# The convolution-history output is folded into the final-norm stage of the kernel

A Trainium2 kernel in raw Bass, reviewed for correctness before it was run.

## The reference

~~~python
import math
import jax, jax.numpy as jnp
from jax import lax
import numpy as np
D_MODEL = 1024
BATCH = 1
SEQ = 1024
DEPTH = 1
DEC_BATCH = 8
DEC_SEQ = 8
PAST_LEN = 4096
PAGE_SIZE = 128
A_HEADS = 6
A_HEAD_DIM = 64
A_WIDTH = A_HEADS * A_HEAD_DIM
DECAY_LORA = 64
ICLR_LORA = 64
GATE_LORA = 128
A_COLS = 3 * A_WIDTH + DECAY_LORA + ICLR_LORA + GATE_LORA
B_HEADS = 6
B_NOPE_DIM = 64
B_ROPE_DIM = 32
B_V_DIM = 64
B_WIDTH = B_HEADS * B_V_DIM
KV_RANK = 256
ROPE_BASE = 10000.0
B_COLS = B_HEADS * (B_NOPE_DIM + B_ROPE_DIM) + KV_RANK + B_ROPE_DIM
Q_BLOCK = 128
C_GROUPS = 4
C_GROUP_DIM = 64
C_WIDTH = C_GROUPS * C_GROUP_DIM
POOL_WINDOWS = (2, 4, 8, 16)
POOL_PREFIX = 15
IN_COLS = A_COLS + B_COLS + C_WIDTH
D_FF = 2816
CONV_WIDTH = 3
NORM_EPS = 1e-6
GN_EPS = A_HEAD_DIM * 1e-5
kernel_name = 'hymba_rwkv7_mla_pool_convglu_step'
def rmsnorm(x, g):
    xf = x.astype(jnp.float32)
    y = xf * lax.rsqrt(jnp.mean(xf * xf, axis=-1, keepdims=True) + NORM_EPS)
    return (y * g.astype(jnp.float32)).astype(x.dtype)
def rope_tables(pos):
    inv = ROPE_BASE ** (-jnp.arange(0, B_ROPE_DIM, 2, dtype=jnp.float32) / B_ROPE_DIM)
    ang = pos.astype(jnp.float32)[:, None] * inv[None, :]
    return jnp.cos(ang), jnp.sin(ang)
def apply_rope(x, cos, sin):
    xf = x.astype(jnp.float32)
    h = xf.shape[-1] // 2
    x1, x2 = xf[..., :h], xf[..., h:]
    return jnp.concatenate([x1 * cos - x2 * sin, x1 * sin + x2 * cos], axis=-1).astype(x.dtype)
def rwkv7_mix(pa, shift_prev, wkv_prev, p):
    Bn, T, _ = pa.shape
    prev = jnp.concatenate([shift_prev[:, None].astype(pa.dtype), pa[:, :-1]], axis=1)
    s = (pa + (prev - pa) * p['mu_shift']).astype(jnp.float32)
    o1, o2, o3 = A_WIDTH, 2 * A_WIDTH, 3 * A_WIDTH
    o4 = o3 + DECAY_LORA
    o5 = o4 + ICLR_LORA
    r, k, v = s[..., :o1], s[..., o1:o2], s[..., o2:o3]
    wd, ad, gd = s[..., o3:o4], s[..., o4:o5], s[..., o5:]
    w_log = -jax.nn.softplus(-(p['decay_w0'] + jnp.tanh(wd) @ p['decay_w2'])) - 0.5
    decay = jnp.exp(-jnp.exp(w_log))
    a = jax.nn.sigmoid(p['iclr_a0'] + ad @ p['iclr_a2'])
    g = jax.nn.sigmoid(gd) @ p['gate_g2']
    hd = lambda t: t.reshape(Bn, T, A_HEADS, A_HEAD_DIM)
    kk = hd(k * p['k_k'])
    kk = kk * lax.rsqrt(jnp.maximum(jnp.sum(kk * kk, axis=-1, keepdims=True), 1e-24))
    k = k * (1.0 + (a - 1.0) * p['k_a'])
    rh, kh, vh, wh, ah = hd(r), hd(k), hd(v), hd(decay), hd(a)
    xs = tuple(jnp.moveaxis(t, 1, 0) for t in (rh, wh, kh, vh, -kk, kk * ah))
    def step(S, inp):
        r_t, w_t, k_t, v_t, a_t, b_t = inp
        sa = jnp.einsum('bhij,bhj->bhi', S, a_t)
        S = S * w_t[:, :, None, :] + sa[..., None] * b_t[:, :, None, :] + v_t[..., None] * k_t[:, :, None, :]
        return S, jnp.einsum('bhij,bhj->bhi', S, r_t)
    S_T, ys = lax.scan(step, wkv_prev.astype(jnp.float32), xs)
    y = jnp.moveaxis(ys, 0, 1)
    mu = jnp.mean(y, axis=-1, keepdims=True)
    var = jnp.mean(jnp.square(y - mu), axis=-1, keepdims=True)
    y = ((y - mu) * lax.rsqrt(var + GN_EPS)).reshape(Bn, T, A_WIDTH) * p['lnx_w'] + p['lnx_b']
    bonus = (jnp.sum(rh * kh * p['r_k'], axis=-1, keepdims=True) * vh).reshape(Bn, T, A_WIDTH)
    out = (y + bonus) * g
    return out.astype(pa.dtype), pa[:, -1], S_T
def mla_mix(pb, pos, past, p):
    Bn, T, _ = pb.shape
    qn_end = B_HEADS * B_NOPE_DIM
    qr_end = qn_end + B_HEADS * B_ROPE_DIM
    c_end = qr_end + KV_RANK
    q_nope = pb[..., :qn_end].reshape(Bn, T, B_HEADS, B_NOPE_DIM)
    q_rope = pb[..., qn_end:qr_end].reshape(Bn, T, B_HEADS, B_ROPE_DIM)
    ckv = rmsnorm(pb[..., qr_end:c_end], p['kv_norm_g'])
    cos, sin = rope_tables(pos)
    q_rope = apply_rope(q_rope, cos[:, None], sin[:, None])
    kr = apply_rope(pb[..., c_end:], cos, sin)
    q_lat = jnp.einsum('bthd,chd->bthc', q_nope, p['w_uk'])
    scale = (B_NOPE_DIM + B_ROPE_DIM) ** -0.5
    f32 = jnp.float32
    if past is None:
        nb = T // Q_BLOCK
        blocks = lambda t: jnp.moveaxis(t.reshape((Bn, nb, Q_BLOCK) + t.shape[2:]), 1, 0)
        def attend(blk):
            ql, qr, qp = blk
            sc = (jnp.einsum('bqhc,bkc->bhqk', ql, ckv, preferred_element_type=f32)
                  + jnp.einsum('bqhr,bkr->bhqk', qr, kr, preferred_element_type=f32)) * scale
            sc = jnp.where(pos[None, :] <= qp[:, None], sc, -jnp.inf)
            pr = jax.nn.softmax(sc, axis=-1)
            return jnp.einsum('bhqk,bkc->bqhc', pr, ckv.astype(f32))
        o = lax.map(attend, (blocks(q_lat), blocks(q_rope), pos.reshape(nb, Q_BLOCK)))
        o_lat = jnp.moveaxis(o, 0, 1).reshape(Bn, T, B_HEADS, KV_RANK)
    else:
        ckv_past, kr_past = past
        L = ckv_past.shape[1]
        s_past = (jnp.einsum('bqhc,blc->bhql', q_lat, ckv_past, preferred_element_type=f32)
                  + jnp.einsum('bqhr,blr->bhql', q_rope, kr_past, preferred_element_type=f32)) * scale
        s_new = (jnp.einsum('bqhc,bkc->bhqk', q_lat, ckv, preferred_element_type=f32)
                 + jnp.einsum('bqhr,bkr->bhqk', q_rope, kr, preferred_element_type=f32)) * scale
        s_new = jnp.where(pos[None, :] <= pos[:, None], s_new, -jnp.inf)
        pr = jax.nn.softmax(jnp.concatenate([s_past, s_new], axis=-1), axis=-1)
        o_lat = (jnp.einsum('bhql,blc->bqhc', pr[..., :L], ckv_past.astype(f32))
                 + jnp.einsum('bhqk,bkc->bqhc', pr[..., L:], ckv.astype(f32)))
    out = jnp.einsum('bthc,chd->bthd', o_lat, p['w_uv']).reshape(Bn, T, B_WIDTH)
    return out.astype(pb.dtype), ckv, kr
def pool_mix(pc, pool_prev, pos, p):
    Bn, T, _ = pc.shape
    u = jnp.concatenate([pool_prev.astype(pc.dtype), pc], axis=1)
    uf = u.astype(jnp.float32)
    cs = jnp.concatenate([jnp.zeros((Bn, 1, C_WIDTH), jnp.float32), jnp.cumsum(uf, axis=1)], axis=1)
    end = cs[:, POOL_PREFIX + 1:]
    groups = []
    for gi, w in enumerate(POOL_WINDOWS):
        sl = slice(gi * C_GROUP_DIM, (gi + 1) * C_GROUP_DIM)
        start = cs[:, POOL_PREFIX + 1 - w:POOL_PREFIX + 1 - w + T, sl]
        cnt = jnp.minimum(pos + 1, w).astype(jnp.float32)[None, :, None]
        groups.append((end[..., sl] - start) / cnt - uf[:, POOL_PREFIX:, sl])
    d = jnp.stack(groups, axis=2)
    y = jnp.einsum('btgc,gcd->btgd', d, p['pool_w']).reshape(Bn, T, C_WIDTH) * p['pool_scale']
    return y.astype(pc.dtype), u[:, -POOL_PREFIX:]
def conv_ffn(xn, conv_prev, p):
    Bn, T, _ = xn.shape
    h = xn @ p['w_up']
    up, gate = h[..., :D_FF], h[..., D_FF:]
    gx = jnp.concatenate([conv_prev.astype(h.dtype), gate], axis=1)
    gc = p['conv_b'] + p['conv_w'][0] * gx[:, 0:T]
    for j in range(1, CONV_WIDTH):
        gc = gc + p['conv_w'][j] * gx[:, j:j + T]
    hh = jax.nn.silu(gc) * up
    return hh @ p['w_down'], gx[:, T:]
def decoder_layer(x, pos, shift_prev, wkv_prev, pool_prev, conv_prev, mla_past, p):
    xn = rmsnorm(x, p['g_mix'])
    proj = xn @ p['w_in']
    pa = proj[..., :A_COLS]
    pb = proj[..., A_COLS:A_COLS + B_COLS]
    pc = proj[..., A_COLS + B_COLS:]
    ya, shift_new, wkv_new = rwkv7_mix(pa, shift_prev, wkv_prev, p)
    yb, ckv_new, kr_new = mla_mix(pb, pos, mla_past, p)
    yc, pool_new = pool_mix(pc, pool_prev, pos, p)
    x = x + jnp.concatenate([ya, yb, yc], axis=-1) @ p['w_out']
    yf, conv_new = conv_ffn(rmsnorm(x, p['g_ffn']), conv_prev, p)
    x = x + yf
    return x, (ckv_new, kr_new, wkv_new, shift_new, pool_new, conv_new)
def stack_layers(outs, i):
    return jnp.stack([o[i] for o in outs], axis=0)
def setup_inputs(seed: int = 0) -> dict:
    key = jax.random.key(seed)
    ks = jax.random.split(key, 40)
    f32 = jnp.float32
    nrm = lambda k, shape, sc: jax.random.normal(k, shape, f32) * sc
    n_pages = PAST_LEN // PAGE_SIZE
    n_pool = (DEC_BATCH * n_pages * 5) // 4
    page_table = jax.random.permutation(ks[4], n_pool)[:DEC_BATCH * n_pages].reshape(DEC_BATCH, n_pages).astype(jnp.int32)
    return {
        'x_prompt': nrm(ks[0], (BATCH, SEQ, D_MODEL), 1.0),
        'x_sample': nrm(ks[1], (DEC_BATCH, DEC_SEQ, D_MODEL), 1.0),
        'cache_kv_latent': nrm(ks[2], (DEPTH, n_pool, PAGE_SIZE, KV_RANK), 1.0),
        'cache_k_rope': nrm(ks[3], (DEPTH, n_pool, PAGE_SIZE, B_ROPE_DIM), 1.0),
        'page_table': page_table,
        'state_wkv': nrm(ks[5], (DEPTH, DEC_BATCH, A_HEADS, A_HEAD_DIM, A_HEAD_DIM), 0.5),
        'state_shift': nrm(ks[6], (DEPTH, DEC_BATCH, A_COLS), 1.0),
        'state_pool': nrm(ks[7], (DEPTH, DEC_BATCH, POOL_PREFIX, C_WIDTH), 1.0),
        'state_conv': nrm(ks[8], (DEPTH, DEC_BATCH, CONV_WIDTH - 1, D_FF), 1.0),
        'norm_mix_g': 1.0 + nrm(ks[9], (DEPTH, D_MODEL), 0.05),
        'w_in': nrm(ks[10], (DEPTH, D_MODEL, IN_COLS), D_MODEL ** -0.5),
        'mu_shift': jax.random.uniform(ks[11], (DEPTH, A_COLS), f32),
        'decay_w0': -2.0 + nrm(ks[12], (DEPTH, A_WIDTH), 0.5),
        'decay_w2': nrm(ks[13], (DEPTH, DECAY_LORA, A_WIDTH), DECAY_LORA ** -0.5),
        'iclr_a0': nrm(ks[14], (DEPTH, A_WIDTH), 0.1),
        'iclr_a2': nrm(ks[15], (DEPTH, ICLR_LORA, A_WIDTH), ICLR_LORA ** -0.5),
        'gate_g2': nrm(ks[16], (DEPTH, GATE_LORA, A_WIDTH), GATE_LORA ** -0.5),
        'k_k': 0.85 + nrm(ks[17], (DEPTH, A_WIDTH), 0.05),
        'k_a': 1.0 + nrm(ks[18], (DEPTH, A_WIDTH), 0.05),
        'r_k': nrm(ks[19], (DEPTH, A_HEADS, A_HEAD_DIM), 0.1),
        'lnx_w': 1.0 + nrm(ks[20], (DEPTH, A_WIDTH), 0.05),
        'lnx_b': nrm(ks[21], (DEPTH, A_WIDTH), 0.02),
        'kv_norm_g': 1.0 + nrm(ks[22], (DEPTH, KV_RANK), 0.05),
        'w_uk': nrm(ks[23], (DEPTH, KV_RANK, B_HEADS, B_NOPE_DIM), KV_RANK ** -0.5),
        'w_uv': nrm(ks[24], (DEPTH, KV_RANK, B_HEADS, B_V_DIM), KV_RANK ** -0.5),
        'pool_w': nrm(ks[25], (DEPTH, C_GROUPS, C_GROUP_DIM, C_GROUP_DIM), C_GROUP_DIM ** -0.5),
        'pool_scale': 1.0 + nrm(ks[26], (DEPTH, C_WIDTH), 0.1),
        'w_out': nrm(ks[27], (DEPTH, D_MODEL, D_MODEL), D_MODEL ** -0.5),
        'norm_ffn_g': 1.0 + nrm(ks[28], (DEPTH, D_MODEL), 0.05),
        'w_up': nrm(ks[29], (DEPTH, D_MODEL, 2 * D_FF), D_MODEL ** -0.5),
        'conv_w': nrm(ks[30], (DEPTH, CONV_WIDTH, D_FF), CONV_WIDTH ** -0.5),
        'conv_b': nrm(ks[31], (DEPTH, D_FF), 0.02),
        'w_down': nrm(ks[32], (DEPTH, D_FF, D_MODEL), D_FF ** -0.5),
        'norm_final_g': 1.0 + nrm(ks[33], (D_MODEL,), 0.05),
    }
def reference(x_prompt, x_sample, cache_kv_latent, cache_k_rope, page_table, state_wkv, state_shift,
              state_pool, state_conv, norm_mix_g, w_in, mu_shift, decay_w0, decay_w2, iclr_a0, iclr_a2,
              gate_g2, k_k, k_a, r_k, lnx_w, lnx_b, kv_norm_g, w_uk, w_uv, pool_w, pool_scale, w_out,
              norm_ffn_g, w_up, conv_w, conv_b, w_down, norm_final_g):
    Bp, Tp, _ = x_prompt.shape
    Bs, Ts, _ = x_sample.shape
    past_len = page_table.shape[1] * PAGE_SIZE
    pos_p = jnp.arange(Tp, dtype=jnp.int32)
    pos_s = past_len + jnp.arange(Ts, dtype=jnp.int32)
    dt = x_prompt.dtype
    zero_shift = jnp.zeros((Bp, A_COLS), dt)
    zero_wkv = jnp.zeros((Bp, A_HEADS, A_HEAD_DIM, A_HEAD_DIM), jnp.float32)
    zero_pool = jnp.zeros((Bp, POOL_PREFIX, C_WIDTH), dt)
    zero_conv = jnp.zeros((Bp, CONV_WIDTH - 1, D_FF), dt)
    xp, xs = x_prompt, x_sample
    outs_p, outs_s = [], []
    for l in range(DEPTH):
        p = dict(g_mix=norm_mix_g[l], w_in=w_in[l], mu_shift=mu_shift[l], decay_w0=decay_w0[l],
                 decay_w2=decay_w2[l], iclr_a0=iclr_a0[l], iclr_a2=iclr_a2[l], gate_g2=gate_g2[l],
                 k_k=k_k[l], k_a=k_a[l], r_k=r_k[l], lnx_w=lnx_w[l], lnx_b=lnx_b[l],
                 kv_norm_g=kv_norm_g[l], w_uk=w_uk[l], w_uv=w_uv[l], pool_w=pool_w[l],
                 pool_scale=pool_scale[l], w_out=w_out[l], g_ffn=norm_ffn_g[l], w_up=w_up[l],
                 conv_w=conv_w[l], conv_b=conv_b[l], w_down=w_down[l])
        xp, st_p = decoder_layer(xp, pos_p, zero_shift, zero_wkv, zero_pool, zero_conv, None, p)
        ckv_past = cache_kv_latent[l][page_table].reshape(Bs, past_len, KV_RANK)
        kr_past = cache_k_rope[l][page_table].reshape(Bs, past_len, B_ROPE_DIM)
        xs, st_s = decoder_layer(xs, pos_s, state_shift[l], state_wkv[l], state_pool[l], state_conv[l],
                                 (ckv_past, kr_past), p)
        outs_p.append(st_p)
        outs_s.append(st_s)
    y_prompt = rmsnorm(xp, norm_final_g)
    y_sample = rmsnorm(xs, norm_final_g)
    return (y_prompt, y_sample,
            stack_layers(outs_p, 0), stack_layers(outs_p, 1), stack_layers(outs_p, 2),
            stack_layers(outs_p, 3), stack_layers(outs_p, 4), stack_layers(outs_p, 5),
            stack_layers(outs_s, 0), stack_layers(outs_s, 1), stack_layers(outs_s, 2),
            stack_layers(outs_s, 3), stack_layers(outs_s, 4), stack_layers(outs_s, 5))
_drawn_inputs = setup_inputs
def setup_inputs(seed=0):
    import zlib
    import numpy as np
    out = dict(_drawn_inputs(seed))
    spreads = {}
    factors = {'cache_kv_latent': 3.638,
     'cache_k_rope': 6.767,
     'k_k': 3.243,
     'lnx_w': 3.591,
     'lnx_b': 8.0,
     'conv_b': 6.088}
    for name, (base, spread) in spreads.items():
        noise = np.random.default_rng([zlib.crc32(name.encode()), seed]).standard_normal(out[name].shape)
        drawn = base * np.exp(spread * noise) if base else spread * noise
        out[name] = __import__('jax').numpy.asarray(drawn.astype(out[name].dtype))
    for name, factor in factors.items():
        out[name] = (out[name] * factor).astype(out[name].dtype)
    return out
~~~

## The kernel before

This version passed the check below.

Parts that the change does not touch are left out, as marked.

~~~python
from contextlib import ExitStack
import numpy as np
import concourse.bass as bass
from concourse import mybir
ALU = mybir.AluOpType
ACT = mybir.ActivationFunctionType
AX_X = mybir.AxisListType.X
F32 = mybir.dt.float32
F32R = mybir.dt.float32r
I32 = mybir.dt.int32
P = 128
D = 1024
KD = D // P
SEQ = 1024
NB = 8
TS = 8
NS = NB * TS
T = SEQ + NS
TT = (T + P - 1) // P
TPAD = TT * P
NPAGE = 32
PAGE = 128
NPOOL = 320
H = 6
HD = 64
AW = H * HD
A_COLS = 3 * AW + 256
A_TILES = A_COLS // P
RANK = 256
ROPE = 32
CW = 256
PRE = 15
DFF = 2816
FT = DFF // P
EPS = 1e-6
GN_EPS = HD * 1e-5
SCALE = float(HD + ROPE) ** -0.5
CHUNK = 64
DECAY = -float(np.exp(-0.5))
CH = [(0, 384), (384, 384), (768, 320)]
NEG = -1e30
OUT_SHAPES = [(1, SEQ, D), (NB, TS, D), (1, 1, SEQ, RANK), (1, 1, SEQ, ROPE), (1, 1, H, HD, HD), (1, 1, A_COLS),
              (1, 1, PRE, CW), (1, 1, 2, DFF), (1, NB, TS, RANK), (1, NB, TS, ROPE), (1, NB, H, HD, HD),
              (1, NB, A_COLS), (1, NB, PRE, CW), (1, NB, 2, DFF)]
VEC = {}
# ... lines 46 to 48 left out
NVEC = sum(n for _, n in VEC.values())
CONST = {}
# ... lines 51 to 54 left out
NCONST = sum(n for _, n in CONST.values())
def constants():
# ... lines 57 to 85 left out
    pos = np.concatenate([np.arange(SEQ), NPAGE * PAGE + np.tile(np.arange(TS), NB)]).astype(f)
    inv = (f(10000.0) ** (-np.arange(0, ROPE, 2, dtype=f) / f(ROPE))).astype(f)
    ang = (pos[:, None] * inv[None]).astype(f)
    rope = np.stack([np.tile(np.cos(ang).T, (8, 1)), np.tile(np.sin(ang).T, (8, 1))], 1).astype(f)
# ... lines 90 to 103 left out
def build(nc, I, outs, upto="all"):
# ... lines 105 to 107 left out
    with ctx:
        def sb(name, words, dt=F32, parts=P):
            return ctx.enter_context(nc.sbuf_tensor(name, [parts, words], dt))
        stage_sems = []
        def sem(name):
            stage_sems.append(nc.alloc_semaphore(name))
            return stage_sems[-1]
        YR = 6
        s_po, s_wo, s_co = (nc.alloc_semaphore(n) for n in ("pool_shift_out", "states_out", "history_out"))
        s_nat = [nc.alloc_semaphore(f"rows_out{i}") for i in range(2)]
        s_y = [nc.alloc_semaphore(f"final_out{i}") for i in range(YR)]
        s_xo = [nc.alloc_semaphore(f"x_spilled{i}") for i in range(3)]
        w_in_sem, s_w, s_wu = ([nc.alloc_semaphore(f"{n}{i}") for i in range(k)]
                               for n, k in (("w_in_in", 2), ("w_out_in", 2), ("w_ffn_in", 3)))
        def new_stage():
            nc.clear_and_free_semaphores(list(stage_sems))
            stage_sems.clear()
            nc.all_engine_barrier()
        PS = [ctx.enter_context(nc.psum_tensor(f"bank{i}", [P, 512], F32)) for i in range(8)]
        R0 = 0
        RA = R0 + KD * T
        RS = RA + KD * T
        RC = RS + A_TILES * TPAD
        RW = RC + (NCONST + 7) // 8 * 8
        RM = RW + 4 * KD * P
        RK_ = RM + 1632
        WORK = 15296
# ... lines 135 to 149 left out
        spill = nc.dram_tensor("residual_spill", (P, KD, T), F32, kind="Internal").ap()
# ... lines 151 to 196 left out
        XR = A_TILES * TPAD - 3 * D
# ... lines 198 to 200 left out
        STATES_AT = 4
        cw = Carve()
        XS = 4
# ... lines 204 to 220 left out
        with nc.Block() as block:
# ... lines 222 to 329 left out
            def _(pe):
                def turn_states():
                    pe.wait_ge(c_nrm, 2 * STATES_AT)
                    pe.wait_ge(s_vec, 16 * len(VEC))
                    pe.transpose(PS[6][:, 0:NVEC], vrows[0:NVEC, :], ident[0:NVEC, 0:NVEC]).then_inc(t_vec, 1)
                    pe.wait_ge(s_st, 80)
                    pe.wait_ge(c_vec, 1)
# ... lines 337 to 371 left out
        A, B = A_COLS, A_COLS + 864
# ... lines 373 to 382 left out
        LW = PRE + SEQ + NB * (PRE + TS)
        PW = 1 + SEQ + NB * (TS + 1)
# ... lines 385 to 403 left out
        def split_hi(i, m, raw, done, free, per):
            act = nc.scalar
            if i >= 2:
                act.wait_ge(free, per * (i - 1))
            act.copy(wsp[i % 2][0][:, 0:m[0], 0:m[1]], raw[:, 0:m[0], 0:m[1]]).then_inc(done, 1)
        def split_lo(i, m, raw, hi_done, done):
            dve = nc.vector
# ... lines 411 to 573 left out
        with nc.Block() as block:
            @block.sync
            def _(sp):
# ... lines 577 to 586 left out
                for q in range(2):
                    sp.dma_start(flat[120 * q:120 * q + 120, :], po_nat[0:120, 1 + q]).then_inc(s_po, 16)
                sp.dma_start(shift_p[0].rearrange("a (m c) -> (a m) c", c=P), sh_nat[0:A_TILES, :]).then_inc(s_po, 16)
                sp.dma_start(shift_s[0].rearrange("b (m c) -> (b m) c", c=P),
# ... lines 591 to 602 left out
            def _(act):
# ... lines 604 to 609 left out
                for q, n in enumerate((30, 120, 120, 99)):
                    dst = po_nat[0:n, q] if q < 3 else sh_nat[0:n, :]
                    nc.scalar.copy(dst, PS[6][0:n, q * P:q * P + P]).then_inc(po_cp, 1)
                for m in range(2):
                    for c, (t0, n) in enumerate(CH):
# ... lines 615 to 617 left out
                for i in range(8):
                    act.wait_ge(v_mm, i + 1)
                    nc.scalar.copy(vnat[:, i], PS[i % 2][:, 0:AW]).then_inc(v_cp, 1)
            @block.gpsimd
            def _(pool):
# ... lines 623 to 668 left out
            def _(pe):
# ... lines 670 to 674 left out
                for q, src in enumerate((po_p, po_s[:, 0:120], po_s[:, 120:240], shift_out)):
                    if q == 3:
                        src = src.rearrange("p j m -> p (j m)")
                    n = src.shape[1]
                    pe.transpose(PS[6][0:n, q * P:q * P + P], src, ident).then_inc(po_t, 1)
                pe.wait_ge(s_pw, 64)
                for m in range(2):
# ... lines 682 to 713 left out
                for i in range(TT):
# ... lines 715 to 719 left out
                    pe.transpose(PS[6 + i % 2][0:n, 256:288], rp[64:96, 1, i * P:i * P + n],
                                 ident[64:96, 64:96]).then_inc(n_t, 1)
        if upto == "latent":
            return
        NX = NB // 2
        NG = NPAGE // 4
        NPT = NG + 1
        NL = 5
        EARLY = 2
# ... lines 729 to 736 left out
        s_pg, s_nm = nc.alloc_semaphore("page_table_in"), nc.alloc_semaphore("tables_in")
        s_k = [[nc.alloc_semaphore(f"rows_in{f}{i}") for i in range(NL)] for f in range(2)]
        s_kx = [nc.alloc_semaphore(f"rope_rows_in{i}") for i in range(NL)]
# ... lines 740 to 768 left out
        NQ = len(pairs)
# ... lines 770 to 818 left out
        with nc.Block() as block:
# ... lines 820 to 856 left out
            def _(pe):
# ... lines 858 to 888 left out
                def turn(u):
                    q, b0 = units[u]
                    for f in range(2):
# ... lines 892 to 895 left out
                        for b in range(min(4, pairs[q][1] + 1 - b0)):
                            last = pe.transpose(PS[4 + f][:, b * P:(b + 1) * P],
                                                prob[it % 3][:, (b0 + b) * P:(b0 + b + 1) * P], ident)
                        last.then_inc(p_t[f], 1)
                def values(u):
# ... lines 901 to 905 left out
                    if b0 == 0 and q >= 2:
                        pe.wait_ge(o_cp, q - 1)
                    for b in range(b0, min(b0 + 4, i + 1)):
                        for f in range(2):
                            h = 2 * m + f
# ... lines 911 to 992 left out
            def _(act):
                def copy_keys(m):
                    for half, b in enumerate(banks_of["keys", m]):
                        act.wait_ge(keys_mm, 2 * m + half + 1)
                        for f in range(2):
                            rows = slice(HD * f, HD * f + HD)
                            nc.scalar.copy(kcat[2 * (m % 2) + f][rows, 512 * half:512 * half + 512],
                                           PS[b][rows, :]).then_inc(keys_cp, 1)
                def weights(it):
# ... lines 1002 to 1006 left out
                    for j, b in enumerate(banks_of["item", it]):
                        n = min(512, w - 512 * j)
                        ins = nc.scalar.activation(prob[it % 3][:, 512 * j:512 * j + n], PS[b][:, 0:n], ACT.Exp,
                                                   bias=stat_a[:, 0, it:it + 1], scale=SCALE,
# ... lines 1011 to 1015 left out
                for q in range(NQ):
# ... lines 1017 to 1020 left out
                    for n, u in enumerate(units_of[q]):
                        copy_weights(nc.scalar.copy, act, u, 1)
                        if n == 0 and q + 1 < NQ:
                            weights(2 * q + 3)
        if upto == "attn":
            return
        new_stage()
        QN = NX * P
        cw = Carve(WORK - 6 * QN)
# ... lines 1030 to 1036 left out
        def of_sample(ap):
            return ap.rearrange("p (f x t) -> p f x t", f=2, x=NX)
        with nc.Block() as block:
            @block.gpsimd
            def _(pool):
                nc.gpsimd.memset(q_rope[:, 2:4], 0.0).then_inc(s_q0, 1)
                nc.gpsimd.memset(q_lat, 0.0).then_inc(s_q0, 1)
            @block.tensor
            def _(pe):
                for m in range(3):
                    for k in range(2):
                        last = pe.transpose(PS[m][:, k * P:(k + 1) * P], w_uk[:, k, m * P:(m + 1) * P], ident)
                last.then_inc(wu_t, 1)
                pe.wait_ge(wu_cp, 3)
# ... lines 1051 to 1079 left out
            def _(act):
                act.wait_ge(s_q0, 1)
                rope_queries(nc.scalar.copy, (2, 3))
                act.wait_ge(ql_mm, 1)
                act.wait_ge(s_q0, 2)
                latent_queries(nc.scalar.copy, 1)
        if upto == "queries":
            return
        new_stage()
        cw = Carve()
        keyT = cw.take(2 * 2 * 2 * 512).rearrange("p (s f k c) -> p s f k c", s=2, f=2, k=2)
# ... lines 1091 to 1100 left out
        NSTEP = len(steps)
        JOINED = 2 + (NPT + 1) // 2
# ... lines 1103 to 1112 left out
        y_mm = sem("decode_values_ready")
        with nc.Block() as block:
            def all_loads(eng, f):
                for j in range(EARLY, len(loads)):
                    if j >= NL:
                        eng.wait_ge(do_mm, step_of(j - NL) + 1)
                    load_rows(eng, j, f)
            @block.sync
            def _(sp):
                sp.dma_start(w_uv2, I["w_uv"][0].rearrange("(k p) h d -> p k (h d)", p=P)).then_inc(s_uv, 16)
                all_loads(sp, 0)
            @block.gpsimd
            def _(pool):
                all_loads(pool, 1)
            @block.tensor
            def _(pe):
                def turn_keys(j, f):
# ... lines 1130 to 1138 left out
                    for k in range(2):
                        for r in range(4):
                            pe.transpose(PS[k][:, r * P:(r + 1) * P], rows[:, r, k * P:(k + 1) * P], ident)
                    pe.transpose(PS[2][:, 0:P], krr[:, slot, :], ident).then_inc(k_t, 1)
                def dscores(s):
                    x, g = steps[s]
# ... lines 1145 to 1169 left out
                def turn_weights(s):
# ... lines 1171 to 1173 left out
                    if steps[s][1] < NG:
                        for r in range(4):
                            last = pe.transpose(PS[5][:, r * P:(r + 1) * P], pr[:, s % 2, r * P:(r + 1) * P], ident)
                    else:
                        last = pe.transpose(PS[5][0:NS, 0:P], pr[:, s % 2, 0:NS], ident)
                    last.then_inc(dp_t, 1)
                def dvalues(s, part_of):
# ... lines 1181 to 1199 left out
                def turn_joined(x):
# ... lines 1201 to 1203 left out
                    for k in range(2):
                        last = pe.transpose(PS[2][:, P + k * P:P + (k + 1) * P],
                                            o_nat[:, x % 2, k * P:(k + 1) * P], ident)
                    last.then_inc(j_t, 1)
                pe.wait_ge(s_nm, 16)
# ... lines 1209 to 1239 left out
            def _(dve):
# ... lines 1241 to 1302 left out
                for s in range(NSTEP):
# ... lines 1304 to 1316 left out
                    if 2 <= g < JOINED and x >= 1:
                        join(x - 1, range(2 * (g - 2), min(2 * (g - 1), NPT)))
                join_max(NX - 1)
                join_sum(NX - 1)
# ... lines 1321 to 1329 left out
            def _(act):
                def copy_keys(j, f):
                    act.wait_ge(k_t, 2 * j + f + 1)
                    if j >= 2:
                        act.wait_ge(ds_mm, step_of(j - 2) + 1)
                    nc.scalar.copy(keyT[:, j % 2, f, 1, :], PS[1][:, :]).then_inc(k_cpb, 1)
                    nc.scalar.copy(krT[:, j % 2, f, :], PS[2][:, 0:P]).then_inc(k_cpb, 1)
                def exps(s):
                    x, g = steps[s]
# ... lines 1339 to 1349 left out
                def copy_joined(x):
                    act.wait_ge(j_t, x + 1)
                    for k in range(2):
                        ins = nc.scalar.copy(q_lat[:, k, x * P:(x + 1) * P], PS[2][:, P + k * P:P + (k + 1) * P])
                    ins.then_inc(j_cp, 1)
                copy_keys(0, 0)
# ... lines 1356 to 1370 left out
        if upto == "decode":
            return
        new_stage()
        cw = Carve()
        AR = cw.take(3 * TT * 2 * P).rearrange("p (m i w t) -> p m i w t", m=3, i=TT, w=2)
# ... lines 1376 to 1396 left out
        sq_tmp = [icl, kkn, k2]
        with nc.Block() as block:
            @block.sync
            def _(sp):
                sp.dma_start(heads_in, I["c_heads"]).then_inc(s_hd, 16)
# ... lines 1402 to 1434 left out
            def _(pool):
                for m in range(3):
# ... lines 1437 to 1441 left out
                    nc.gpsimd.tensor_tensor(sT[:, 3 + m], k2, di, ALU.mult).then_inc(p_pool, 1)
            @block.tensor
            def _(pe):
                pe.wait_ge(s_hd, 16)
# ... lines 1446 to 1528 left out
        if upto == "operands":
            return
        new_stage()
        cw = Carve(loop_base)
        hb = cw.take(5 * 1536).rearrange("p (h b w) -> p h b w", h=5, b=6)
# ... lines 1534 to 1562 left out
        NQ, MP, XX, ND, PA, PB = range(6)
        NPT_ = TT - 1
        SOLVE = ["NQ", "MP", "NT", "MV", "P2", "T2", "P4", "T4", "P8", "T8", "AP", "ZT", "H1", "H2", "H3"]
        SOLVE_S = ["NQ", "MP", "NT", "MV", "P2", "T2", "P4", "T4", "AP"]
        ON_DVE = {"NQ", "MP", "NT", "T2", "T4", "T8", "H1", "H2", "H3", "RT", "GH", "CH"}
# ... lines 1568 to 1612 left out
        def product_of(pe, i, what, h, b):
            if what == "nat":
                for m in range(3):
                    x = AR[:, m, i, 0] if h == 0 else sT[:, 3 * (h - 1) + m, i * P:(i + 1) * P]
                    last = pe.transpose(b[:, m * P:(m + 1) * P], x, ident)
                return last
            two = [(slice(HD * f, HD * f + HD), 2 * h + f) for f in range(2)]
# ... lines 1620 to 1672 left out
            if what == "NT":
                taken(pe, op(i, "NQ", h))
                return pe.transpose(b[:, 0:P], buf(h, NQ, i)[:, 0:P], ident)
            if what == "MV":
                taken(pe, op(i, "MP", h))
# ... lines 1678 to 1748 left out
        def take_act(act, turn):
            def u_by_chunk(i, h):
                taken(act, op(i, "H3", h))
                for c in range(2):
                    tr = slice(HD * c, HD * c + HD)
                    ins = nc.scalar.copy(u_by[tr, h, c], buf(h, XX)[tr, HD:P])
                ins.then_inc(rw_uby, 1)
            for i, what, h in sequence(turn):
# ... lines 1757 to 1761 left out
                if what == "nat":
                    act.wait_ge(rw_lone, 2 * H * (i + 1))
                    ins = nc.scalar.copy(sT[:, 3 * h - 3:3 * h, i * P:(i + 1) * P],
                                         b[:, 0:AW].rearrange("p (m t) -> p m t", m=3))
                    if i < NPT_ and h != 2:
                        for c in range(2):
                            tr = slice(HD * c, HD * c + HD)
                            ins = nc.scalar.copy((b_by if h == 1 else v_by)[tr, c], b[tr, 0:AW])
                elif what == "MV":
                    ins = nc.scalar.copy(buf(h, XX)[:, HD:P], b[:, HD * (h % 2):HD * (h % 2) + HD])
                elif what == "Y":
                    ins = nc.scalar.copy(AR[:, h, i, 0], b[:, 0:P])
                else:
                    dst, w = {"P2": (buf(h, PA), 256), "P4": (buf(h, PB), 256), "P8": (buf(h, ND)[:, 0:P], P),
                              "AP": (buf(h, XX)[:, 0:P], P), "ZT": (buf(h, ND)[:, P:], P)}[what]
                    ins = nc.scalar.copy(dst, b[:, 0:w])
                ins.then_inc(rw_act, 1)
                if what == "ZT" and h == H - 1:
# ... lines 1780 to 1793 left out
        def diagonals(pool, i):
            pool.wait_ge(rw_lone, 2 * H * (i + 1))
            for h in range(H):
# ... lines 1797 to 1801 left out
                pool.wait_ge(rw_diag, H * i + h + 1)
                nc.gpsimd.tensor_tensor(tinv[:, h], buf(h, ND)[:, P:], ident, ALU.add).then_inc(rw_tinv, 1)
        with nc.Block() as block:
            @block.gpsimd
            def _(pool):
# ... lines 1807 to 1813 left out
                for i in range(NPT_):
                    diagonals(pool, i)
                    lone_heads(pool, i + 1)
            @block.tensor
            def _(pe):
                for i in range(NPT_):
# ... lines 1820 to 1832 left out
        SL = sT[:, 3:5, 0:768].rearrange("p a (q c) -> p a q c", q=2)
# ... lines 1834 to 1844 left out
        def s_taken(eng, q):
# ... lines 1846 to 1851 left out
            else:
                eng.wait_ge(sm_act, q - 11)
        with nc.Block() as block:
            @block.sync
            def _(sp):
                for b in range(NB):
# ... lines 1858 to 1861 left out
            def _(pool):
# ... lines 1863 to 1865 left out
                for h in range(H):
                    if h >= 4:
                        pool.wait_ge(sm_mm, 24 + h - 3)
                    nc.gpsimd.tensor_tensor(vm[h % 4].rearrange("p (b v) -> p b v", b=NB),
                                            nat(i8, 6, slice(h * HD, (h + 1) * HD))[0:NS].unsqueeze(1)
                                            .broadcast_to([NS, NB, HD]), of_sequence, ALU.mult).then_inc(sm_vm, 1)
            @block.tensor
            def _(pe):
                products(pe, i8)
# ... lines 1875 to 1877 left out
                for m in range(3):
                    for q in range(4):
                        last = pe.transpose(PS[m][:, q * P:(q + 1) * P], SL[:, q // 2, q % 2, m * P:(m + 1) * P], ident)
                last.then_inc(st_t, 1)
                pe.wait_ge(st_cp, 3)
                for q in range(34):
# ... lines 1884 to 1891 left out
                    if what == 0:
                        last = pe.matmul(b[rows, 0:NS], x[:, 0:HD], ident[:, 0:NS], start=True, stop=True)
                    elif what == 1:
                        s_taken(pe, h)
                        pe.matmul(b[rows, 0:NS], x[:, HD:P], ident[:, 0:NS], start=True, stop=False,
                                  skip_group_check=True)
                        for s in range(NB):
# ... lines 1899 to 1910 left out
                    elif what == 3:
                        s_taken(pe, 6 + h)
                        last = pe.matmul(b[0:NS, 0:HD], ut[rows, m, 0:NS], ident[rows, 64 * (h % 2):64 * (h % 2) + 64],
                                         start=True, stop=True)
                    elif what == 4:
# ... lines 1916 to 1919 left out
                    elif q < 33:
                        m = q - 30
                        pe.wait_ge(sm_new, 2 * (m + 1))
                        for k in range(4):
                            last = pe.transpose(b[:, k * P:(k + 1) * P], s0[m][:, k * P:(k + 1) * P], ident)
                    else:
                        for m in range(3):
                            last = pe.transpose(b[0:HD, m * P:(m + 1) * P], states[:, nch % 4, m], ident)
                    last.then_inc(sm_mm, 1)
            @block.vector
# ... lines 1930 to 1957 left out
            def _(act):
                take_act(act, i8)
                for q in range(18):
# ... lines 1961 to 1965 left out
                    w = NS if what < 2 else P
                    nc.scalar.copy(dst[:, 0:w], b[rows, 0:w]).then_inc(sm_act, 1)
                for q in range(30, 34):
                    act.wait_ge(sm_mm, q + 1)
                    b = PS[q % 8]
                    if q < 33:
                        m = q - 30
                        nc.scalar.copy(SL[:, :, :, m * P:(m + 1) * P],
                                       b[:, :].rearrange("p (a q c) -> p a q c", a=2, q=2)).then_inc(sm_act, 1)
                    else:
                        nc.scalar.copy(hss_out, b[0:HD, 0:AW]).then_inc(sm_act, 1)
        if upto == "recur_s":
            return
        new_stage()
        cw = Carve(loop_base)
        ysq = [cw.take(384) for _ in range(2)]
# ... lines 1982 to 1985 left out
        NJ = len(jobs)
# ... lines 1987 to 1993 left out
        s_xr, s_hd = sem("residual_back"), sem("head_sums_in2")
        with nc.Block() as block:
            @block.sync
            def _(sp):
                sp.dma_start(heads_in, I["c_heads"]).then_inc(s_hd, 16)
# ... lines 1999 to 2009 left out
                sp.wait_ge(s_wo, 16 * 9)
            @block.tensor
            def _(pe):
                def mean(j):
# ... lines 2014 to 2097 left out
        if upto == "mixed":
            return
        new_stage()
        LO_NOW = 3
        mx2 = split_pair("mixed", RS + A_TILES * TPAD - KD * T, RK_, KD * T, KD)
# ... lines 2103 to 2118 left out
        ffn_raw = [tiled(work[:, WORK - (i + 1) * KD * P:][:, 0:KD * P]) for i in range(3)]
        with nc.Block() as block:
            def out_hi(act, m):
                act.wait_ge(s_w[m % 2], 16 * (m // 2 + 1))
                split_hi(m, (KD, P), wraw[m % 2], w_hi, op_mm, 3)
            @block.sync
            def _(sp):
                for j in range(2):
                    c0 = DFF if j == 0 else 0
                    sp.dma_start(ffn_raw[j], w_up[:, :, c0:c0 + P]).then_inc(s_wu[j], 16)
                for m in range(2, KD):
                    sp.wait_ge(w_lo, m - 1)
                    sp.dma_start(wraw[m % 2], w_out[:, :, m * P:(m + 1) * P]).then_inc(s_w[m % 2], 16)
            @block.tensor
            def _(pe):
                for m in range(KD):
# ... lines 2135 to 2155 left out
            def _(act):
                out_hi(act, 0)
                for c, k in parts:
                    t0, n = CH[c]
                    nc.scalar.copy(mx2[0][:, k, t0:t0 + n], mixT[:, k, t0:t0 + n]).then_inc(x_hi, 1)
                out_hi(act, 1)
                act.wait_ge(x_lo, KD * 3)
# ... lines 2163 to 2177 left out
                for c, (t0, n) in enumerate(CH):
                    act.wait_ge(n_sp, c + 1)
                    nc.scalar.copy(rstd[:, t0:t0 + n], PS[(6, 7, 5)[c]][:, 0:n])
            @block.vector
            def _(dve):
# ... lines 2183 to 2222 left out
        if upto == "outproj":
            return
        new_stage()
        GROUPS = [4, 4, 4, 4, 3, 3]
        G = max(GROUPS)
# ... lines 2228 to 2236 left out
        NW = len(stream)
# ... lines 2238 to 2242 left out
        S2 = KD * T
        gend = sT_[:, S2:S2 + 18 * FT].rearrange("p (j f) -> p j f", f=FT)
        S2 += (18 * FT + 7) // 8 * 8
        cv, hraw = sT_[:, S2:S2 + T], sT_[:, S2 + T:S2 + 2 * T]
# ... lines 2247 to 2249 left out
        GW = 2 + SEQ + NB * (2 + TS)
# ... lines 2251 to 2264 left out
        def down_after(f):
            gi = max(i for i in range(len(GROUPS)) if first_of[i] <= f)
            return KD * gi
        with nc.Block() as block:
            def ffn_hi(act, j):
                act.wait_ge(s_wu[j % 3], 16 * (j // 3 + 1))
                split_hi(j, (rows_w(j), P), wraw[j % 3], w_hi, f_mm, 3)
            def ffn_lo(dve, j):
                split_lo(j, (rows_w(j), P), wraw[j % 3], w_hi, w_lo)
            @block.sync
            def _(sp):
                for j, item in enumerate(stream):
# ... lines 2277 to 2286 left out
                    sp.dma_start(wraw[j % 3][:, 0:rows_w(j)], src).then_inc(s_wu[j % 3], 16)
            @block.tensor
            def _(pe):
                for j, item in enumerate(stream):
# ... lines 2291 to 2305 left out
            def _(pool):
# ... lines 2307 to 2309 left out
                for f in range(FT):
# ... lines 2311 to 2315 left out
                    p_seq, s_seq = seg(gring[f % 2], 2)
                    nc.gpsimd.tensor_copy(gend[:, 0:2, f], p_seq[:, SEQ - 2:SEQ])
                    nc.gpsimd.tensor_copy(gend[:, 2:18, f].rearrange("p (b t) -> p b t", b=NB),
                                          s_seq[:, :, TS:TS + 2]).then_inc(f_st, 1)
            @block.scalar
            def _(act):
# ... lines 2322 to 2328 left out
                for j, item in enumerate(stream):
                    if item[0] == "gate":
                        gate(j, item[1])
                    elif item[0] == "up":
                        f = item[1]
                        act.wait_ge(f_up, 3 * f + 3)
                        if down_after(f):
                            act.wait_ge(f_dn, 3 * down_after(f))
                        nc.scalar.copy(h2[0][:, slot_of(f)], hraw).then_inc(f_hh, 1)
                    if j + 2 < NW:
                        ffn_hi(act, j + 2)
            @block.vector
            def _(dve):
                link = chain(dve, f_steps)
                def take_gate(j, f):
# ... lines 2344 to 2346 left out
                    for c, (t0, n) in enumerate(CH):
                        g = 3 * j + c
                        dve.wait_ge(f_mm, g + 1)
                        k = min(n, SEQ - t0)
                        ins = dve.tensor_tensor(p_seq[:, t0:t0 + k], PS[g % 8][:, 0:k], rstd[:, t0:t0 + k], ALU.mult)
                        if c == 2:
# ... lines 2353 to 2363 left out
                        w = vec("conv_w", t * FT + f)
                        if t == 0:
                            dve.tensor_scalar(cv[:, 0:SEQ], p_all[:, 0:SEQ], w, vec("conv_b", f), ALU.mult, ALU.add)
                            link(dve.tensor_scalar(cv_s, s_all[:, :, 0:TS], w, vec("conv_b", f), ALU.mult, ALU.add))
                        else:
                            dve.scalar_tensor_tensor(out=cv[:, 0:SEQ], in0=p_all[:, t:t + SEQ], scalar=w,
                                                     in1=cv[:, 0:SEQ], op0=ALU.mult, op1=ALU.add)
                            ins = dve.scalar_tensor_tensor(out=cv_s, in0=s_all[:, :, t:t + TS], scalar=w, in1=cv_s,
                                                           op0=ALU.mult, op1=ALU.add)
                            if t == 1:
                                link(ins)
                            else:
                                ins.then_inc(f_conv, 1)
                def inner(j, f):
                    dve.wait_ge(f_tanh, f + 1)
                    link(dve.scalar_tensor_tensor(out=hraw, in0=hraw, scalar=1.0, in1=cv, op0=ALU.add,
                                                  op1=ALU.mult))
                    link(dve.tensor_tensor(hraw, hraw, rstd, ALU.mult))
                    for c, (t0, n) in enumerate(CH):
                        g = 3 * j + c
                        dve.wait_ge(f_mm, g + 1)
                        dve.scalar_tensor_tensor(out=hraw[:, t0:t0 + n], in0=PS[g % 8][:, 0:n], scalar=0.5,
                                                 in1=hraw[:, t0:t0 + n], op0=ALU.mult, op1=ALU.mult
                                                 ).then_inc(f_up, 1)
                    dve.wait_ge(f_hh, f + 1)
                    dve.tensor_tensor(h2[1][:, slot_of(f)], hraw, h2[0][:, slot_of(f)].bitcast(F32), ALU.subtract
                                      ).then_inc(f_hl, 1)
                ffn_lo(dve, 0)
                ffn_lo(dve, 1)
                for j, item in enumerate(stream):
                    if item[0] == "gate":
                        take_gate(j, item[1])
                        conv(item[1])
                    elif item[0] == "up":
                        inner(j, item[1])
                    else:
                        m = item[2]
                        for c, (t0, n) in enumerate(CH):
                            dve.wait_ge(f_mm, 3 * j + c + 1)
                            dve.tensor_tensor(xT[:, m, t0:t0 + n], PS[(3 * j + c) % 8][:, 0:n], xT[:, m, t0:t0 + n],
                                              ALU.add).then_inc(f_dn, 1)
                    if j + 2 < NW:
                        ffn_lo(dve, j + 2)
        if upto == "down":
            return
        cnat = wring[:, 0:4 * P].rearrange("p (q c) -> p q c", q=4)
        g_t, g_cp = sem("history_turned"), sem("history_copied")
        with nc.Block() as block:
            @block.sync
            def _(sp):
                sp.wait_ge(g_cp, 1)
                sp.dma_start(conv_p[0, 0].rearrange("t (f c) -> (t f) c", c=P), cnat[0:44, 0]).then_inc(s_co, 16)
                flat = conv_s[0].rearrange("b t (f c) -> (b t f) c", c=P)
                for q in range(3):
                    n = min(P, 352 - q * P)
                    sp.dma_start(flat[q * P:q * P + n, :], cnat[0:n, q + 1]).then_inc(s_co, 16)
            @block.tensor
            def _(pe):
                flat = gend.rearrange("p j f -> p (j f)")
                for q, (a, n) in enumerate(((0, 44), (44, P), (44 + P, P), (44 + 2 * P, 96))):
                    last = pe.transpose(PS[7][0:n, q * P:(q + 1) * P], flat[:, a:a + n], ident)
                last.then_inc(g_t, 1)
            @block.scalar
            def _(act):
                act.wait_ge(g_t, 1)
                for q, n in enumerate((44, P, P, 96)):
                    ins = nc.scalar.copy(cnat[0:n, q], PS[7][0:n, q * P:(q + 1) * P])
                ins.then_inc(g_cp, 1)
        new_stage()
        g_last = work[:, 0:D]
        yrow = [work[:, D * (1 + i):D * (2 + i)] for i in range(YR)]
        junk = work[:, (1 + YR) * D:(1 + YR) * D + 512]
        fs = small[:, 0:5 * TT].rearrange("p (i a) -> p i a", i=TT)
        s_gl, e_t, e_sq, e_sum, e_rt, e_ri, e_y = (sem("final_gain_in"), sem("final_turned"), sem("final_squared"),
                                                   sem("final_sum"), sem("final_root"), sem("final_recip"),
                                                   sem("final_scaled"))
        with nc.Block() as block:
            @block.sync
            def _(sp):
                sp.dma_start(g_last, I["norm_final_g"].partition_broadcast(P)).then_inc(s_gl, 16)
                for i in range(TT):
                    n = rows_of(i)
                    sp.wait_ge(e_y, 2 * i + 2)
                    dst = y_prompt[0, i * P:(i + 1) * P, :] if i < TT - 1 else y_sample.rearrange("b t d -> (b t) d")
                    sp.dma_start(dst, yrow[i % YR][0:n, :]).then_inc(s_y[i % YR], 16)
                for j in range(YR):
                    sp.wait_ge(s_y[j], 16 * len(range(j, TT, YR)))
                sp.wait_ge(s_co, 64)
            @block.tensor
            def _(pe):
                for i in range(TT):
                    n = rows_of(i)
                    if i >= 4:
                        pe.wait_ge(e_y, 2 * (i - 3))
                    for k in range(KD):
                        last = pe.transpose(PS[2 * (i % 4) + k // 4][0:n, (k % 4) * P:(k % 4 + 1) * P],
                                            xT[:, k, i * P:i * P + n], ident)
                    last.then_inc(e_t, 1)
            @block.scalar
            def _(act):
                def squares(i):
                    n = rows_of(i)
                    act.wait_ge(e_t, i + 1)
                    for j in range(2):
                        k = 2 * i + j
                        if k >= 1:
                            act.wait_ge(e_sq, k)
                        nc.scalar.activation(junk[0:n, :], PS[2 * (i % 4) + j][0:n, :], ACT.Square,
                                             accum_out=fs[0:n, i, j:j + 1]).then_inc(e_sq, 1)
                squares(0)
                for i in range(TT):
                    n = rows_of(i)
                    if i + 1 < TT:
                        squares(i + 1)
                    act.wait_ge(e_sum, i + 1)
                    nc.scalar.activation(fs[0:n, i, 3:4], fs[0:n, i, 2:3], ACT.Sqrt, scale=1.0 / D,
                                         bias=epsc[0:n, 0:1]).then_inc(e_rt, 1)
            @block.vector
            def _(dve):
                def total(i):
                    n = rows_of(i)
                    dve.wait_ge(e_sq, 2 * i + 2)
                    dve.tensor_tensor(fs[0:n, i, 2:3], fs[0:n, i, 0:1], fs[0:n, i, 1:2], ALU.add).then_inc(e_sum, 1)
                def scaled(i, j):
                    n = rows_of(i)
                    dve.scalar_tensor_tensor(out=yrow[i % YR][0:n, 512 * j:512 * j + 512],
                                             in0=PS[2 * (i % 4) + j][0:n, :], scalar=fs[0:n, i, 4:5],
                                             in1=g_last[0:n, 512 * j:512 * j + 512], op0=ALU.mult,
                                             op1=ALU.mult).then_inc(e_y, 1)
                dve.wait_ge(s_gl, 16)
                total(0)
                for i in range(TT):
                    n = rows_of(i)
                    dve.wait_ge(e_rt, i + 1)
                    dve.reciprocal(fs[0:n, i, 4:5], fs[0:n, i, 3:4]).then_inc(e_ri, 1)
                    dve.wait_ge(e_ri, i + 1)
                    if i >= YR:
                        dve.wait_ge(s_y[i % YR], 16 * (i // YR))
                    scaled(i, 0)
                    if i + 1 < TT:
                        total(i + 1)
                    scaled(i, 1)
def kernel(**inputs):
    import numpy as _np
    import concourse.bacc as _bacc
    from concourse import mybir as _mybir
    from concourse.bass_utils import run_bass_kernel_spmd as _run
    nc = _bacc.Bacc("TRN2", target_bir_lowering=False, num_devices=1)
    arrays, args = {}, {}
    for name, a in {**inputs, **constants()}.items():
        a = _np.ascontiguousarray(a)
        arrays[f"in_{name}_dram"] = a
        args[name] = nc.dram_tensor(f"in_{name}_dram", a.shape, _mybir.dt.from_np(a.dtype), kind="ExternalInput").ap()
    outs = [nc.dram_tensor(f"out_{i}_dram", shape, _mybir.dt.float32, kind="ExternalOutput").ap()
            for i, shape in enumerate(OUT_SHAPES)]
    build(nc, args, outs)
    r = _run(nc, [arrays], core_ids=[0])
    return tuple(r.results[0][f"out_{i}_dram"] for i in range(len(OUT_SHAPES)))
~~~

## The change

The convolution history was turned, copied and stored in a block of its own between the feed-forward stage and the final norm. The change moves that work into the final block. The Tensor engine turns the history first and goes straight on to the token tiles. The Vector engine, idle until the first squares arrive, takes the PSUM copies from the Scalar engine. This saves one block with its barrier.

~~~diff
--- before.py
+++ after.py
@@ -2405,32 +2405,11 @@
                     if j + 2 < NW:
                         ffn_lo(dve, j + 2)
         if upto == "down":
             return
+        new_stage()
         cnat = wring[:, 0:4 * P].rearrange("p (q c) -> p q c", q=4)
         g_t, g_cp = sem("history_turned"), sem("history_copied")
-        with nc.Block() as block:
-            @block.sync
-            def _(sp):
-                sp.wait_ge(g_cp, 1)
-                sp.dma_start(conv_p[0, 0].rearrange("t (f c) -> (t f) c", c=P), cnat[0:44, 0]).then_inc(s_co, 16)
-                flat = conv_s[0].rearrange("b t (f c) -> (b t f) c", c=P)
-                for q in range(3):
-                    n = min(P, 352 - q * P)
-                    sp.dma_start(flat[q * P:q * P + n, :], cnat[0:n, q + 1]).then_inc(s_co, 16)
-            @block.tensor
-            def _(pe):
-                flat = gend.rearrange("p j f -> p (j f)")
-                for q, (a, n) in enumerate(((0, 44), (44, P), (44 + P, P), (44 + 2 * P, 96))):
-                    last = pe.transpose(PS[7][0:n, q * P:(q + 1) * P], flat[:, a:a + n], ident)
-                last.then_inc(g_t, 1)
-            @block.scalar
-            def _(act):
-                act.wait_ge(g_t, 1)
-                for q, n in enumerate((44, P, P, 96)):
-                    ins = nc.scalar.copy(cnat[0:n, q], PS[7][0:n, q * P:(q + 1) * P])
-                ins.then_inc(g_cp, 1)
-        new_stage()
         g_last = work[:, 0:D]
         yrow = [work[:, D * (1 + i):D * (2 + i)] for i in range(YR)]
         junk = work[:, (1 + YR) * D:(1 + YR) * D + 512]
         fs = small[:, 0:5 * TT].rearrange("p (i a) -> p i a", i=TT)
@@ -2440,8 +2419,14 @@
         with nc.Block() as block:
             @block.sync
             def _(sp):
                 sp.dma_start(g_last, I["norm_final_g"].partition_broadcast(P)).then_inc(s_gl, 16)
+                sp.wait_ge(g_cp, 1)
+                sp.dma_start(conv_p[0, 0].rearrange("t (f c) -> (t f) c", c=P), cnat[0:44, 0]).then_inc(s_co, 16)
+                flat = conv_s[0].rearrange("b t (f c) -> (b t f) c", c=P)
+                for q in range(3):
+                    n = min(P, 352 - q * P)
+                    sp.dma_start(flat[q * P:q * P + n, :], cnat[0:n, q + 1]).then_inc(s_co, 16)
                 for i in range(TT):
                     n = rows_of(i)
                     sp.wait_ge(e_y, 2 * i + 2)
                     dst = y_prompt[0, i * P:(i + 1) * P, :] if i < TT - 1 else y_sample.rearrange("b t d -> (b t) d")
@@ -2450,10 +2435,16 @@
                     sp.wait_ge(s_y[j], 16 * len(range(j, TT, YR)))
                 sp.wait_ge(s_co, 64)
             @block.tensor
             def _(pe):
+                flat = gend.rearrange("p j f -> p (j f)")
+                for q, (a, n) in enumerate(((0, 44), (44, P), (44 + P, P), (44 + 2 * P, 96))):
+                    last = pe.transpose(PS[7][0:n, q * P:(q + 1) * P], flat[:, a:a + n], ident)
+                last.then_inc(g_t, 1)
                 for i in range(TT):
                     n = rows_of(i)
+                    if i == 3:
+                        pe.wait_ge(g_cp, 1)
                     if i >= 4:
                         pe.wait_ge(e_y, 2 * (i - 3))
                     for k in range(KD):
                         last = pe.transpose(PS[2 * (i % 4) + k // 4][0:n, (k % 4) * P:(k % 4 + 1) * P],
@@ -2489,8 +2480,12 @@
                     dve.scalar_tensor_tensor(out=yrow[i % YR][0:n, 512 * j:512 * j + 512],
                                              in0=PS[2 * (i % 4) + j][0:n, :], scalar=fs[0:n, i, 4:5],
                                              in1=g_last[0:n, 512 * j:512 * j + 512], op0=ALU.mult,
                                              op1=ALU.mult).then_inc(e_y, 1)
+                dve.wait_ge(g_t, 1)
+                for q, n in enumerate((44, P, P, 96)):
+                    ins = dve.tensor_copy(cnat[0:n, q], PS[7][0:n, q * P:(q + 1) * P])
+                ins.then_inc(g_cp, 1)
                 dve.wait_ge(s_gl, 16)
                 total(0)
                 for i in range(TT):
                     n = rows_of(i)
~~~

## The check

The check is the build for the chip, then a run in the instruction-level simulator with its race detector on. The run must end, and the outputs must be finite and agree with the reference within bounds. The ways it can end:

A. it passes
B. a data race: two accesses to the same memory (SBUF, PSUM or DRAM) that nothing orders, a PSUM bank conflict among them
C. a semaphore race: a wait that different increments can meet, or an increment or clear that is not ordered with a wait and can change what the wait sees
D. deadlock or hang: instructions wait on each other for ever, whether the build finds the cycle, the simulator stops, or the run times out
E. NaN or inf turns up in an output or on the way
F. wrong values: finite, but they differ from the reference by more than the check allows
G. a read of memory that was never written or still holds another tile's data, or an access out of bounds
H. the build refuses the kernel: no space, an operand or instruction that the hardware rules do not allow, or a check of the builder such as low-precision accumulation
I. the chip stops the program with an error

## The review, before the run

**PSUM bank 7.** This is the riskiest place, because the history and token tile 3 now share the bank within one block.
- The Tensor engine writes four history transposes into `PS[7]`, and `last.then_inc(g_t, 1)` closes them. The Vector engine reads them only after `dve.wait_ge(g_t, 1)`.
- Token tile i uses banks 2(i%4) and 2(i%4)+1, so tiles 0, 1 and 2 write banks 0 to 5 while the Vector engine may still read bank 7. No bank is shared there.
- Tile 3 writes banks 6 and 7 and is preceded by `if i == 3: pe.wait_ge(g_cp, 1)`. `g_cp` rises on the last of four in-order Vector copies, so all reads of bank 7 are over.
- Tile 7 returns to bank 7 behind `e_y >= 8`, as before.
- The Scalar engine reads bank 7 only in `squares(3)`, after `e_t >= 4`, which follows tile 3's transposes.

**Increment on the last copy only.** The old Scalar code also signalled four copies with one increment. The Vector engine already does the like in `conv`, where one `link` covers two instructions.

**Semaphore counts.**
- `g_t` has one increment and one waiter at 1. `g_cp` has one increment and two waiters at 1, SP and the Tensor engine.
- Both are allocated after the moved `new_stage()`, so they are neither cleared nor freed while in use.
- `s_co` still receives 4 × 16 = 64 and is awaited at 64. It is not a stage semaphore.
- `e_t`, `e_sq`, `e_sum`, `e_rt`, `e_ri` and `e_y` keep their counts, since the history work touches none of them.

**Deadlock.** The history transposes wait on nothing, so `g_t` always comes. The Vector copies wait only on `g_t`, and they precede `s_gl` and `total(0)`. SP issues the `g_last` load before it waits on `g_cp`, and it reaches its first `e_y` wait afterwards. There is no cycle.

**Stage boundary.** `new_stage()` now directly follows the feed-forward block, as it follows other blocks in the file. Its clear relies on the block's exit having ordered the engines. The old kernel already relied on that exit: the Tensor engine read `gend`, written by GpSimd, in the next block with no semaphore between. The weight loads use `s_wu`, which is not cleared here, so no DMA increment can meet the clear.

**`gend`.** It is now read during the final stage. It lies in `sT_` at offset `KD * T`, while the final stage writes `work`, `small` and `wring`. No write meets it.

**`cnat`.** It is the first 512 words of `wring`. By the offsets, the 4096 words from `RW` to `RM` look like the weight ring, apart from `work`, where `g_last`, `yrow` and `junk` take 7680 words. The elided view definitions are not visible. However, the old version also left the stores from `cnat` in flight through the final stage and waited on `s_co` only at its end. An overlap would therefore have been a hazard already. The split weights that used `wring` are finished before the barrier.

**Store ordering.** SP reads `cnat` only after `sp.wait_ge(g_cp, 1)`, and nothing writes it again.

**Operands and values.** `dve.tensor_copy(cnat[0:n, q], PS[7][0:n, q * P:(q + 1) * P])` has shape [n, 128] on both sides. Both start at partition 0, with n = 44, 128, 128 and 96, exactly the rows that the transposes write. One PSUM input is legal on the Vector engine (the Trainium skill, "PSUM — Partial Sum Buffer"). The data is fp32 throughout, so the engine change does not alter values. The DRAM indexing is copied unchanged: 44 + 352 rows match 2 × 22 and 16 × 22.

**Least trusted place.** It is the reuse of bank 7 at tile 3. The explicit wait at i = 3 closes it, since the `i >= 4` wait would not cover that tile.

Chances: A 0.94, B 0.025, C 0.01, D 0.005, E 0.002, F 0.005, G 0.005, H 0.006, I 0.002.

Forecast: A.

## The result

The version passed the check.

## Which parts matter

Each of these was run through the same check:

- the change without its part at lines 2409 to 2432 (from `cnat = wring[:, 0:4 * P].rearrange("p (q c) -> p q c", q=4)`) of the kernel before: failed with a data race ("RaceCondition: Single-core race (core 0) / WRITE(weight_ring_53) without proper synchronization with prior op READ(weight_ring_53) that updates history_out to 16, but this WRITE only waited on history_out >= 0. The prior op is SDMA packets on HWDGE queue of SP (qSPDynamicHW) engines 0,1,2,3,4,5,6,7,8,9,10 (#497 on engine 0). / Prior Instruction I-28907 :  SP DMACopy wait:S[history_copied]>=1 out=[dt.float32@out_7_dram_set:[[128, 44], [1, 128]]] in=[dt.float32@weight_ring_53_set:[[4096, 44], [1, 128]]] queue=qSPDynamicHW mode=Copy oob_is_err=True cce_op=A")
- the change without its part at lines 2444 to 2444 (from `for i in range(TT):`) of the kernel before: deadlocked ("DeadlockException: Deadlock detected! / simulate(): machine quiescent with 5 timeline(s) still parked — deadlock: /   core 0 I-29167: parked on SemWait { wait: SyncWait { sync_type: semaphore, id: 102, ant_name: Some("history_out"), wait_mode: sem_ge_imm, wait_value: Some(64), wait_reg: None }, receive_overhead_ns: 0 }")
- the change without its part at lines 2454 to 2456 (from `for i in range(TT):`) of the kernel before: deadlocked ("DeadlockException: Deadlock detected! / simulate(): machine quiescent with 45 timeline(s) still parked — deadlock: /   core 0 I-28921: parked on SemWait { wait: SyncWait { sync_type: semaphore, id: 122, ant_name: Some("history_copied"), wait_mode: sem_ge_imm, wait_value: Some(1), wait_reg: None }, receive_overhead_ns: 0 }")

## Why

The version passed, with the race detector on. What follows is read from the code, and the three runs settle some of it.

**Bank 7.** The Tensor engine puts four history transposes into `PS[7]` and signals with `last.then_inc(g_t, 1)`. The Vector engine copies them out after `dve.wait_ge(g_t, 1)`. Token tile i takes banks 2(i%4) and 2(i%4)+1, so tiles 0 to 2 use banks 0 to 5 and stay clear of bank 7.

Tile 3 takes banks 6 and 7. The `i >= 4` wait does not reach it, so `if i == 3: pe.wait_ge(g_cp, 1)` is the only line that holds its transposes behind the Vector copies. With TT = 9, tile 7 is the next user of bank 7. It waits for `e_y` at 8, which is both halves of tiles 0 to 3.

By the code, losing the wait at tile 3, or placing it at tile 4, would leave the Tensor engine's write unordered with the Vector engine's read of the same bank. No run isolates that line. The run without lines 2454 to 2456 took the transposes out along with it.

**The history ring `cnat`.** The four copies write it, `g_cp` rises on the last, and SP loads nothing from it before `sp.wait_ge(g_cp, 1)`. Nothing writes it afterwards.

The run that kept the old block shows how thin the margin is. The history is then stored twice, and the ring is written again while the first store may still read it. The detector reported that the write "only waited on history_out >= 0" against the SP store to `out_7_dram`. By the code, the later writer is the added `dve.tensor_copy`. The block exit and the `new_stage()` between the two did not order that store. Removing the old block is therefore part of what makes the change correct.

That report also prints a row pitch of 4096 words for the ring, which agrees with `RW` to `RM`.

**Counts.** `s_co` gets four stores of 16, which is 64, and SP waits for 64 at its end. Waiting for the whole total makes it safe for four transfers to share the semaphore. With the SP part left out, the old stores are gone and no new ones are issued. The simulator then stopped on "history_out" at 64.

**Order of the engines.** SP waits for `g_cp` before it waits for any `e_y`. The Vector engine waits for `g_t` before it reaches `total(0)`. The Tensor engine does the transposes first and waits for nothing before them, so the chain starts.

With the Tensor part left out, nothing raises `g_t`. The Vector engine, first in the chain, cannot reach its copies, and SP, later in the chain, waits for `g_cp`. The report names the wait on "history_copied" at 1. By the code, the Tensor engine would then stop at tile 4 and the Scalar engine at `e_sum`.

**Stage boundary.** `new_stage()` now stands before `g_t` and `g_cp` are allocated, so both live through the block that uses them. In the old order the call would have freed them before the final block. The line range of the first run suggests that this was also true there, but the race was reported first. That slip by itself is not run.

**Not settled.** The Vector copies and the moved `new_stage()` were not left out separately. No run measures whether the kernel became faster.

## On a chip

On trn2, accesses by two engines to one PSUM bank and quadrant at the same time raise an error and can return wrong data, according to the Trainium skill, "PSUM — Partial Sum Buffer"; the code orders bank 7 with `g_t` and `g_cp`, but nothing shown ran on a chip. One increment on the last of four Vector copies relies on the earlier three having landed by then; the simulator accepted this, and no chip run shown confirms it. The time saved is also open, since no timing is shown.

## The review in hindsight

The forecast of A was right. The deciding step was to map token tiles to banks, find that tile 3 is the first to return to bank 7, and see that the `i >= 4` wait would not cover it while `if i == 3` with `pe.wait_ge(g_cp, 1)` does.

The counts also held. The run without the SP part shows that `s_co` does not reach 64 without the moved stores; that four stores of 16 make 64 is read from the code. The run without the Tensor part confirms that SP's progress hangs on the chain from `g_t` to `g_cp`.

The remark that nothing writes `cnat` again proved to be load-bearing: once the old block stayed in place, a second write raced with the store. The review inferred a 4096-word ring from the offsets, and the tool's report prints that pitch. One slip is harmless: the review says that the Scalar engine reads bank 7 only in `squares(3)`, but `squares(7)` reads it too, after `e_t` at 8. The bank 7 argument itself was not isolated by any run.

## What to carry to other kernels

When work moves from a block of its own into a later one, list each PSUM bank it uses and find the first trip of the host loop that takes that bank again; the loop's own reuse wait may begin only at a later trip. Check that the old copy of the work is gone: a staging buffer written a second time while an earlier store still reads it is a race, and in the run shown a block exit and a stage change did not order that store. Recount every semaphore that outlives the move, since a final wait hangs when even one of its expected stores is missing.
